# A change to a kernel

A Trainium2 kernel in raw Bass. Each change is traced through the code before it is run; then its result is given, and at the end why.

## The inputs

From the reference program:

~~~python
D_MODEL = 1024
BATCH = 1
SEQ = 128
DEPTH = 1
DEC_BATCH = 1
DEC_SEQ = 512
PAST_LEN = 128
GRID_W = 64
EPS = 1e-6
FOURIER_GROUPS = 8
FOURIER_GROUP_DIM = 128
FOURIER_DIM = FOURIER_GROUPS * FOURIER_GROUP_DIM
D_INNER = 2 * D_MODEL
HEAD_DIM = 64
N_HEADS = D_INNER // HEAD_DIM
N_GROUPS = 4
HEADS_PER_GROUP = N_HEADS // N_GROUPS
D_STATE = 128
GN = N_GROUPS * D_STATE
CONV_DIM = D_INNER + 2 * GN
CONV_W = 5
CHUNK = 128
COL_Z = FOURIER_DIM
COL_XBC = COL_Z + D_INNER
COL_DT = COL_XBC + CONV_DIM
COL_GATE = COL_DT + 2 * N_HEADS
D_IN_PROJ = COL_GATE + 2 * D_MODEL
PEER_HEADS = 8
N_KEYS = 128
N_EXPERTS = N_KEYS * N_KEYS
D_KEY = 256
HALF_KEY = D_KEY // 2
TOPK = 16
TOKEN_BLOCK = 128
kernel_name = 'hybrid_fnet_ssd_peer_diffusion_step'
_drawn_inputs = setup_inputs
def setup_inputs(seed: int = 0) -> dict:
    key = jax.random.key(seed)
    ks = jax.random.split(key, 32)
    f32 = jnp.float32
    nrm = lambda k, shape, s: jax.random.normal(k, shape, f32) * s
    dt0 = jnp.exp(jax.random.uniform(ks[14], (DEPTH, 2, N_HEADS), f32, np.log(1e-3), np.log(1e-1)))
    return {
        'x_prompt': nrm(ks[0], (BATCH, SEQ, D_MODEL), 1.0),
        'x_sample': nrm(ks[1], (DEC_BATCH, DEC_SEQ, D_MODEL), 1.0),
        'state_ssd': nrm(ks[2], (DEC_BATCH, DEPTH, 2, N_HEADS, HEAD_DIM, D_STATE), 0.1),
        'c': nrm(ks[3], (DEC_BATCH, D_MODEL), 1.0),
        'c_ctx': nrm(ks[4], (D_MODEL,), 1.0),
        'w_ada': nrm(ks[5], (DEPTH, D_MODEL, 6 * D_MODEL), 0.3 * D_MODEL ** -0.5),
        'b_ada': nrm(ks[6], (DEPTH, 6 * D_MODEL), 0.02),
        'norm_mix_pre': 1.0 + nrm(ks[7], (DEPTH, D_MODEL), 0.02),
        'norm_mix_post': 1.0 + nrm(ks[8], (DEPTH, D_MODEL), 0.02),
        'norm_ffn_pre': 1.0 + nrm(ks[9], (DEPTH, D_MODEL), 0.02),
        'norm_ffn_post': 1.0 + nrm(ks[10], (DEPTH, D_MODEL), 0.02),
        'w_in': nrm(ks[11], (DEPTH, D_MODEL, D_IN_PROJ), D_MODEL ** -0.5),
        'w_conv': nrm(ks[12], (DEPTH, CONV_W, CONV_DIM), CONV_W ** -0.5),
        'b_conv': nrm(ks[13], (DEPTH, CONV_DIM), 0.02),
        'a_log': jnp.log(jax.random.uniform(ks[15], (DEPTH, 2, N_HEADS), f32, 1.0, 16.0)),
        'dt_bias': dt0 + jnp.log(-jnp.expm1(-dt0)),
        'd_skip': 1.0 + nrm(ks[16], (DEPTH, 2, N_HEADS), 0.1),
        'ssd_norm': 1.0 + nrm(ks[17], (DEPTH, D_INNER), 0.02),
        'w_fourier': nrm(ks[18], (DEPTH, FOURIER_DIM, D_MODEL), FOURIER_DIM ** -0.5),
        'w_ssd_out': nrm(ks[19], (DEPTH, D_INNER, D_MODEL), D_INNER ** -0.5),
        'w_out': nrm(ks[20], (DEPTH, D_MODEL, D_MODEL), D_MODEL ** -0.5),
        'peer_query': nrm(ks[21], (DEPTH, D_MODEL, PEER_HEADS * D_KEY), D_MODEL ** -0.5),
        'peer_sub_keys': nrm(ks[22], (DEPTH, PEER_HEADS, 2, N_KEYS, HALF_KEY), HALF_KEY ** -0.5),
        'peer_u': nrm(ks[23], (DEPTH, N_EXPERTS, D_MODEL), D_MODEL ** -0.5),
        'peer_v': nrm(ks[24], (DEPTH, N_EXPERTS, D_MODEL), D_MODEL ** -0.5),
    }
def setup_inputs(seed=0):
    import zlib
    import numpy as np
    out = dict(_drawn_inputs(seed))
    spreads = {}
    factors = {'state_ssd': 3.555,
     'norm_mix_post': 4.766,
     'norm_ffn_post': 8.0,
     'd_skip': 2.868,
     'ssd_norm': 4.597}
    for name, (base, spread) in spreads.items():
        noise = np.random.default_rng([zlib.crc32(name.encode()), seed]).standard_normal(out[name].shape)
        drawn = base * np.exp(spread * noise) if base else spread * noise
        out[name] = __import__('jax').numpy.asarray(drawn.astype(out[name].dtype))
    for name, factor in factors.items():
        out[name] = (out[name] * factor).astype(out[name].dtype)
    return out
~~~

## The kernel

This version passes the check below. Parts that the changes do not touch are left out, as marked.

~~~python
from contextlib import ExitStack, contextmanager
import numpy as np
import concourse.bass as bass
from concourse import mybir
from concourse.bass import ds
F32 = mybir.dt.float32
BF16 = mybir.dt.bfloat16
U32 = mybir.dt.uint32
I32 = mybir.dt.int32
ACT = mybir.ActivationFunctionType
ALU = mybir.AluOpType
AX = mybir.AxisListType
P = 128
D = 1024
KT = D // P
# ... lines 16 to 21 left out
DI = HEADS * HD
# ... lines 23 to 27 left out
D_IN = COL_GATE + 2 * D
PH, TOPK, NKEY = 8, 16, 128
# ... lines 30 to 88 left out
def gates_before():
    at, done, s = {}, 0, 0
    places = [(name, i) for name in WITH if name[:2] != "WO" for i in range(4)]
    for name, i in places + [(name, i) for i in range(4) for name in ("WO0", "WO1")]:
        at[name, i] = []
        while done >= TOPK * (s + 1):
            at[name, i].append(s)
            s += 1
        done += WITH[name][i]
    return at, s, done
GATES, GATES_DONE, STEPS_DONE = gates_before()
PICKS = PH * TOPK
APART, WHOLE = (1, 2), (3, 4)
GATHERED = 3 * PICKS
U_SLOT = [k % 4 for k in range(PICKS + 32)] + [2 + k % 4 for k in range(PICKS + 32, GATHERED)]
V_SLOT = [k % 4 for k in range(GATHERED)]
def turns(slots):
    seen, number, before = {}, [], []
    for k, slot in enumerate(slots):
        before.append(seen.get(slot, (0, None))[1])
        seen[slot] = (seen.get(slot, (0, None))[0] + 1, k)
        number.append(seen[slot][0])
# ... lines 111 to 113 left out
APART_LEAD = 40
ASTEPS = 2 * PICKS + APART_LEAD
CTX_BESIDE = (5, 5, 5, 5, 4, 4, 0, 0)
APART_BESIDE = (0, 0, 0, 0, 0, 4, 8, 8)
APART_TOP_BESIDE = {3: 0, 5: 1, 7: 2}
APART_TOP_AT = {16 * n - 9: n for n in range(3, 2 * PH)}
APART_EARLY = 20
SOFTMAX_AT = 8
# ... lines 122 to 128 stand in the diff
NSLOT = 6
BLOCKS = ([("u", i) for i in FIRST_ORDER]
          + [blk for i in SECOND_ORDER for blk in (("v", i), ("u", HALF + i))]
          + [("v", HALF + i) for i in SECOND_ORDER])
B_SLOT = ([n % NSLOT for n in range(HALF)] + [n % NSLOT for n in range(2 * HALF)] + [n % NSLOT for n in range(HALF)])
B_TURN, B_BEFORE = turns(B_SLOT)
B_NUMBER = {blk: n for n, blk in enumerate(BLOCKS)}
U_ORDER = FIRST_ORDER + [HALF + i for i in SECOND_ORDER]
S_NUMBER = {i: n for n, i in enumerate(U_ORDER)}
def after_step(n):
# ... lines 139 to 146 stand in the diff
        step = after_step(n)
# ... lines 148 to 163 stand in the diff
BESIDE = {2: 3, 5: 4, 8: 5}
THIRDS = (0, 3, 6, KT)
COPY_AT = {u + 1: i for u, i in BESIDE.items()}
CONV_AT = {2: 2, 4: 3, 7: 4}
SILU_AT = {1: 0, 2: 1, 3: 2, 5: 3, 8: 4}
# ... lines 169 to 177 left out
class Chain:
    def __init__(self, eng, sem):
        self.eng, self.sem, self.n, self.marks = eng, sem, 0, 0
    def __call__(self, ins, wait=None):
        ins.then_inc(self.sem, 1)
        self.n, self.marks = self.n + 1, self.marks + 1
        if wait:
            wait(self.eng, self.sem, self.n)
        else:
            self.eng.wait_ge(self.sem, self.n)
    @contextmanager
    def loop(self, count, steps):
        start, before = self.n, self.marks
# ... lines 191 to 195 left out
def layer_kernel(nc, a, outs):
    y_out, st_out = outs
    with ExitStack() as ctx:
        def sb(name, shape, dt=F32):
            return ctx.enter_context(nc.sbuf_tensor(name, shape, dt))
        def sem(name):
            return ctx.enter_context(nc.semaphore(name))
        bank = [ctx.enter_context(nc.psum_tensor(f"bank{i}", [P, 512], F32)) for i in range(8)]
# ... lines 204 to 222 left out
        KB = 256
        arena = sb("arena", [P, 200 * KB])
        def at(kb, n):
            o = int(kb * KB)
            assert o + n <= 200 * KB, (kb, n)
            return arena[:, o:o + n]
# ... lines 229 to 235 left out
        x0 = at(92, NT * D).rearrange("p (t c) -> p t c", t=NT)
        pos0 = at(112, 4 * D).rearrange("p (t c) -> p t c", t=4)
        adar = at(52, 6 * D)
# ... lines 239 to 254 left out
        Us = [at(kb, NT * 512).rearrange("p (t c) -> p t c", t=NT) for kb in (92, 119.5)]
# ... lines 256 to 263 left out
        yTl = [at(kb, 4 * LAT).rearrange("p (k t) -> p k t", k=4) for kb in (158, 54, 64, 74)]
        a_c = at(186, D)
        a_l = at(142, 4 * D).rearrange("p (t c) -> p t c", t=4)
# ... lines 267 to 270 left out
        mix_c, x1_c, h2c = at(127.25, D), at(110, D), at(114, D)
        mix_l = at(68, 4 * D).rearrange("p (t c) -> p t c", t=4)
        x1_l = at(0, 4 * D).rearrange("p (t c) -> p t c", t=4)
        pos1 = at(142, 4 * D).rearrange("p (t c) -> p t c", t=4)
        rows = [[at(kb, D) for kb in two] for two in ((92, 84), (96, 88), (106, 158), (131.25, 162))]
        h2Tc = at(102, KT * P).rearrange("p (k t) -> p k t", k=KT)
        h2a = at(178, 2 * D).rearrange("p (t c) -> p t c", t=2)
        h2Tp = [at(kb, KT * 2 * P).rearrange("p (k t) -> p k t", k=KT) for kb in (52, 150)]
# ... lines 279 to 302 left out
        score_a = [at(kb, 2 * P) for kb in (*range(142, 150), *range(158, 162), 127.25, 128.25, 129.25, 130.25)]
        urow = [at(kb, D) for kb in (92, 96, 190, 194, 110, 114)]
        vrow = [at(kb, D) for kb in (166, 170, 174, 186)]
        pv_c, pv_a = at(135.25, D), [at(16, D), at(178, D)]
        tables_c = [at(125.75 + 0.5 * i, PICKS) for i in range(3)]
        tables_a = [at(kb, 2 * PICKS) for kb in (198, 199, 108)]
# ... lines 309 to 316 stand in the diff
            first = PICKS
            got = tables_c[which][:, n:n + count] if n < first else tables_a[which][:, n - first:n - first + count]
            return got.bitcast(I32) if which == 0 else got
        IDX, DTAB, WTAB = range(3)
        scratch = at(118, 6 * KB)
# ... lines 322 to 335 left out
        iota = shp[:, 6, :]
        S = {}
        def s(name):
            if name not in S:
                S[name] = sem(name)
            return S[name]
        NAMES = ("consts_in x_in pos_in w_free tm_full tm_free tr_full tr_free cond_ready ada_rows ada_done coef_ready "
                 "identb_ready x_ready ssq1 var1 std1 xn_ready wdt_in dt_full nega v_ready softp dA_ready cs_full "
                 "tmc_ready exps_ready tabs_ready ch_full ch_free conv_done silu_done cb_full cb_done h0_in "
                 "xd_ready st_full st_free cst_out eb_ready dAg_ready e_full e_done m_done yo_full y_full csb_ready csT_full csT_ready "
                 "y_free xD_ready d1_full d1_act d1_dve d2_act d2_full d2_free chm_in posm_in gt_used "
# ... lines 347 to 359 stand in the diff
        def wait_alone(eng, semaphore, value):
            eng.wait_ge(semaphore, value)
            if not isinstance(value, int):
                eng.sem_inc(s("waited"), 1)
        @block.sync
        def _(sp):
# ... lines 366 to 414 left out
            def slot_free(n):
# ... lines 416 to 421 left out
                elif name[0] == "Q":
                    sp.wait_ge(s("fq_full"), 8 * int(name[1]) + 8)
                elif who == "l" and name[:2] == "WO":
# ... lines 425 to 427 left out
            def load_tail(who, name):
# ... lines 429 to 431 left out
                src = {"Z": lambda: win[:, :, COL_Z + 512 * j:COL_Z + 512 * j + 512],
                       "FO": lambda: wf[:, :, wide],
                       "GA": lambda: win[:, :, COL_GATE + 512 * j:COL_GATE + 512 * j + 512],
                       "GB": lambda: win[:, :, COL_GATE + D + 512 * j:COL_GATE + D + 512 * j + 512],
# ... lines 436 to 469 left out
            def block_free(n):
                before = B_BEFORE[n]
                if before is None:
# ... lines 473 to 475 left out
                kind, i = BLOCKS[before]
                if kind == "u":
                    sp.wait_ge(s("s_full"), S_NUMBER[i] + 1)
                else:
                    sp.wait_ge(s("av_done"), i + 1)
            def load_block(n):
                kind, i = BLOCKS[n]
# ... lines 483 to 494 stand in the diff
        def _(pe):
            for nm in ("y_full",):
                pe.nop().then_inc(s(nm), 1)
            mm = nc.tensor.matmul
# ... lines 499 to 502 left out
            def ada_rows(n, slot, first=False):
# ... lines 504 to 507 left out
                for k in range(KT):
                    last = mm(bank[slot][0:2, :], cond[:, k, :], w[:, k, :], start=(k == 0), stop=(k == KT - 1))
# ... lines 510 to 520 left out
            def transpose_unit(u, blocks, bk=None):
                if not isinstance(u, int) or u >= 2:
                    pe.wait_ge(s("tr_free"), u - 1)
                b = bank[5 + (u % 2 if bk is None else bk)]
# ... lines 525 to 532 left out
            def xbc_tile(g, i, thirds=(0, 1, 2)):
# ... lines 534 to 542 left out
                for k in ks:
                    mm(bank[2][:, :], w[:, k, c0:c0 + P], hT[:, k, P:TOK], start=(k == 0), stop=(k == KT - 1),
# ... lines 545 to 547 left out
                for k in range(KT):
                    last = mm(bank[3][:, 0:P], w[:, k, c0:c0 + P], hT[:, k, 0:P],
# ... lines 550 to 557 left out
            for t in range(NT):
                for k in range(KT):
                    last = mm(bank[7][:, 64 * t:64 * t + 64], hT[:, k, t * P:(t + 1) * P], wdt[:, k, :],
# ... lines 561 to 565 left out
            for d in range(2):
                mm(b7[:, :, 32 * d:32 * d + 32], tri[d], dA[:, :, 32 * d:32 * d + 32], start=True, stop=True)
            mm(bank[0][:, 0:320], ones, dA.rearrange("p t h -> p (t h)"), start=True, stop=True).then_inc(s("cs_full"), 1)
            pe.wait_ge(s("identb_ready"), 1)
            def fourier_tile(q):
# ... lines 571 to 578 left out
                for k in range(KT):
                    last = mm(bank[2 + q % 2][:, :], hT[:, k, t * P:(t + 1) * P], w[:, k, :],
# ... lines 581 to 585 left out
            def scan_group(g, overlap):
# ... lines 587 to 598 left out
                for c in range(NT):
                    b = bank[4][:, c * P:(c + 1) * P] if c < 4 else bank[7][:, 0:P]
                    last = mm(b, BT[:, c * P:(c + 1) * P], CT[:, c * P:(c + 1) * P], start=True, stop=True)
                last.then_inc(s("cb_full"), 1)
                pe.wait_ge(s("tr_free"), g * XB_UNITS + T_XB + 7)
                for k, (d, c) in enumerate(STATES):
# ... lines 605 to 609 left out
                    mm(bank[k % 2][:, :], Btok[:, c, :], xd[:, k, :], start=True, stop=True).then_inc(s("st_full"), 1)
# ... lines 611 to 748 left out
            for j in range(4):
# ... lines 750 to 754 left out
                for i in range(4):
                    for k in range(KT):
                        last = mm(bank[j % 2][:, i * P:(i + 1) * P], w[:, k, i * P:(i + 1) * P], h2Tc[:, k, :],
# ... lines 758 to 760 left out
            for q4 in range(4):
                pe.wait_ge(s("ch_free"), 6 * NG + q4 + 1)
                for i in range(4):
                    hi = 4 * q4 + i
                    last = mm(bank[(2, 3, 4, 7)[q4]][:, i * P:(i + 1) * P], qTc[:, hi, :], keys[:, hi, :],
# ... lines 766 to 798 left out
            def out_of_tile(t):
                for j in range(2):
# ... lines 801 to 804 left out
                    for k in range(KT):
                        last = mm(bank[q % 5][:, :], rows_of(k), w[:, k, :], start=(k == 0), stop=(k == KT - 1))
# ... lines 807 to 818 left out
            def queries(half, pair):
# ... lines 820 to 826 left out
                for k in range(KT):
                    last = mm(bank[n % 4][:, 0:2 * P], w[:, k, c0:c0 + P], h2Tp[1 - pair][:, k, :],
                              start=(k == 0), stop=(k == KT - 1))
                last.then_inc(s("fq_full"), 1)
            def scores(h):
                for pair in range(2):
# ... lines 833 to 835 left out
                    for t in range(2):
                        for i in range(2):
                            last = mm(bank[4 + (2 * h + pair) % 4][:, (2 * t + i) * P:(2 * t + i + 1) * P],
# ... lines 839 to 856 left out
            def s_block(i):
                n, number = S_NUMBER[i], B_NUMBER["u", i]
                pe.wait_ge(b_in[B_SLOT[number]], 16 * B_TURN[number])
                if n >= 2:
                    pe.wait_ge(s("s_out"), n - 1)
                ut = blocks[B_SLOT[number]].rearrange("p (k j) -> p k j", k=KT)
                for k in range(KT):
                    last = mm(bank[4 + n % 2][:, 0:2 * P], ut[:, k, :], h2Tp[1][:, k, :], start=(k == 0), stop=(k == KT - 1))
                last.then_inc(s("s_full"), 1)
            def turn_tables():
                pe.wait_ge(s("gw_done"), 1)
                for w, table in enumerate((ij_w[0], ij_w[1], d_w)):
                    for t in range(2):
# ... lines 870 to 888 stand in the diff
                        last = mm(bank[2 * t + half][:, :], Aw[:, i % HALF, t * P:t * P + P], v[:, 512 * half:512 * half + 512],
                                  start=(i == 0), stop=(i == NKEY - 1), skip_group_check=True)
                last.then_inc(s("av_done"), 1)
            pe.wait_ge(s("fs_out"), 2 * PH)
            for n, i in enumerate(FIRST_ORDER):
                s_block(i)
                if n == 58:
# ... lines 896 to 909 stand in the diff
        def _(act):
            A = nc.scalar.activation
            ch = Chain(act, s("act"))
            act.wait_ge(s("consts_in"), 16 * len(CONSTS))
            A(cond[:], cond[:], ACT.Silu).then_inc(s("cond_ready"), 1)
            A(hrow[:, 0, :], hrow[:, 0, :], ACT.Exp).then_inc(s("nega"), 1)
            def take_ada(n):
                act.wait_ge(s("w_free"), n + 1)
                A(adar[0:2, 512 * n:512 * n + 512], bank[n % 2][0:2, :], ACT.Copy).then_inc(s("ada_rows"), 1)
# ... lines 919 to 921 left out
            for t in range(NT):
                act.wait_ge(s("x_ready"), t) if t else act.wait_ge(s("x_in"), 16 * NT)
                A(sq[:, t * D:(t + 1) * D], x0[:, t, :], ACT.Square, accum_out=stat[:, t:t + 1]).then_inc(s("ssq1"), 1)
# ... lines 925 to 938 left out
            def into_cin(g, i):
# ... lines 940 to 942 left out
                A(cin[:, i % 2, 2:130], bank[3][:, 0:P], ACT.Copy)
                A(cin[:, i % 2, 134:646], bank[2][:, :], ACT.Copy).then_inc(s("ch_free"), 1)
# ... lines 945 to 957 left out
            def take_fourier(q):
# ... lines 959 to 962 left out
                A(Us[j][:, t, :], bank[2 + q % 2][:, :], ACT.Copy).then_inc(s("tm_free"), 1)
            def scan_exps(g, overlap):
# ... lines 965 to 973 left out
                A(cbT[:, 0:4, :], bank[4][:, :].rearrange("p (t c) -> p t c", t=4), ACT.Copy)
                A(cbT[:, 4, :], bank[7][:, 0:P], ACT.Copy).then_inc(s("cb_done"), 1)
# ... lines 976 to 1010 left out
            def square(n, src, col, dst=None):
                if n >= 3:
                    act.wait_ge(s("sq_done"), n - 2)
                A(dump[n % 2] if dst is None else dst, src, ACT.Square, accum_out=stat[:, col:col + 1]).then_inc(s("sq_done"), 1)
# ... lines 1015 to 1020 left out
            def take_so(who, name):
                for i, t in enumerate(TILES[who]):
# ... lines 1023 to 1025 left out
                    take(Q[who, name] + i, gt[:, n % 4, 0:256], ACT.Copy, 256, scale=stat[:, 30 + t:31 + t])
# ... lines 1027 to 1041 left out
            def gates(item):
                act.wait_ge(s("u_used"), (item + 1) * TOPK)
                if item >= PH:
                    e, g_ = entries(DTAB, item * TOPK, TOPK), entries(WTAB, item * TOPK, TOPK)
                    A(e, e, ACT.Exp, accum_out=esum_a[:, item - PH:item - PH + 1])
                    A(g_, g_, ACT.Gelu_apprx_tanh).then_inc(s("ge_done"), 1)
                    return
                if item:
                    act.wait_ge(s("w_done"), item)
                A(ex, entries(DTAB, item * TOPK, TOPK), ACT.Exp, accum_out=esum)
                A(ge, dots[item % 2], ACT.Gelu_apprx_tanh).then_inc(s("ge_done"), 1)
# ... lines 1053 to 1058 left out
            def take_odd(f):
# ... lines 1060 to 1062 left out
                A(odds[f % 2], bank[f % 2][:, EVEN:LAT], ACT.Copy).then_inc(s("d2_act"), 1)
            for f in range(KT):
# ... lines 1065 to 1067 left out
                A(Pq[:, f % 2, 0:LAT], bank[5 + f % 2][:, :], ACT.Copy).then_inc(s("d1_act"), 1)
# ... lines 1069 to 1092 left out
            for i, t in enumerate(LAT4):
                take(Q["l", "FO0"] + i, a_out(t, slice(0, 512)), ACT.Copy)
            for j in range(4):
                act.wait_ge(s("ch_full"), 6 * NG + j + 1)
                A(qTc[:, 4 * j:4 * j + 4, :], bank[j % 2][:, :].rearrange("p (i t) -> p i t", i=4),
                  ACT.Copy).then_inc(s("ch_free"), 1)
            for u in range(4):
                act.wait_ge(s("sc_full"), u + 1)
                A(score_c[:, 512 * u:512 * u + 512], bank[(2, 3, 4, 7)[u]][:, :], ACT.Copy).then_inc(s("sc_free"), 1)
            for i, t in enumerate(LAT4):
                between("l", "FO1", i)
                take(Q["l", "FO1"] + i, a_out(t, slice(512, 1024)), ACT.Copy)
# ... lines 1105 to 1118 left out
            act.wait_ge(s("topk_done"), PH)
# ... lines 1120 to 1127 left out
            def take_h2(n):
                t = WO_ORDER[n]
                for h in range(2):
                    u = T_HL + 2 * n + h
                    act.wait_ge(s("tr_full"), u + 1)
                    A(h2Tp[t // 2 - (t % 2 == 0)][:, 4 * h:4 * h + 4, (t + 1) % 2 * P:((t + 1) % 2 + 1) * P],
                      bank[5 + u % 2][:, :].rearrange("p (k t) -> p k t", k=4), ACT.Copy).then_inc(s("tr_free"), 1)
# ... lines 1135 to 1148 left out
            def take_queries(half, pairs=(0, 1)):
                for pair in pairs:
# ... lines 1151 to 1154 left out
                    A(qTl[n % 8], bank[n % 4][:, 0:2 * P], ACT.Copy).then_inc(s("fq_out"), 1)
            def take_scores(h):
                act.wait_ge(s("fs_full"), 2 * h + 1)
                A(score_w[:, :, 256 * h:256 * h + 256], bank[4 + (2 * h) % 4][:, :].rearrange("p (t n) -> p t n", t=2),
                  ACT.Copy).then_inc(s("fs_out"), 1)
                act.wait_ge(s("fs_full"), 2 * h + 2)
                for t in range(2):
                    last = A(score_a[PH * t + h], bank[4 + (2 * h + 1) % 4][:, 256 * t:256 * t + 256], ACT.Copy)
                last.then_inc(s("fs_out"), 1)
            def tile_norm(n, src, out):
                ch(A(out, src, ACT.Square, accum_out=pstat[:, n, 0:1]))
                A(pstat[:, n, 1:2], pstat[:, n, 0:1], ACT.Sqrt, bias=eps[:], scale=1.0 / D).then_inc(s("pv_done"), 1)
# ... lines 1167 to 1176 left out
            for half in range(2, 2 * PH):
# ... lines 1178 to 1180 left out
                if half == 8:
                    for item in late:
                        gates(item)
            take_scores(PH - 1)
            def take_s(n, i):
                act.wait_ge(s("s_full"), n + 1)
                if i >= HALF:
                    act.wait_ge(s("av_done"), i - HALF + 1)
                elif i == 32:
                    act.wait_ge(s("topw_done"), 2 * PH)
                elif i == 48:
                    act.wait_ge(s("u_used"), PICKS + 30)
                A(Aw[:, i % HALF, :], bank[4 + n % 2][:, 0:2 * P], ACT.Gelu_apprx_tanh).then_inc(s("s_out"), 1)
            for n, i in enumerate(FIRST_ORDER):
                take_s(n, i)
                if n == 30:
                    act.wait_ge(s("vc_used"), PICKS)
                    tile_norm(0, pv_c, h2c)
# ... lines 1199 to 1201 left out
                for item in APART_GATES.get(("first", n), []):
                    gates(item)
                if n == 54:
                    store(0, 1)
            act.wait_ge(s("tw_full"), 1)
# ... lines 1207 to 1236 stand in the diff
            tile_norm(2, pv_a[1], scratch[:, 0:D])
            store(2, 3)
            act.wait_ge(s("av_done"), NKEY)
            for t in range(2):
                for half in range(2):
                    last = A(scratch[:, 512 * half:512 * half + 512], bank[2 * t + half][:, :], ACT.Square,
# ... lines 1243 to 1246 left out
            for t in range(2):
                act.wait_ge(s("pv_done"), 4 + t)
                A(pstat[:, 3 + t, 3:4], pstat[:, 3 + t, 1:2], ACT.Sqrt, bias=eps[:], scale=1.0 / D).then_inc(s("pv_done"), 1)
# ... lines 1250 to 1252 left out
        def _(pool):
            TT = nc.gpsimd.tensor_tensor
            with pool.Fori(0, NG) as g:
# ... lines 1256 to 1258 left out
                for k, (d, c) in enumerate(STATES):
                    if k < 4:
                        wait_alone(pool, s("tr_free"), g * XB_UNITS + T_XB + TURN.index(c) + 1)
                    TT(xd[:, k, :].rearrange("p (r w) -> p r w", r=HG), x8[c],
                       dtd[:, c, ds(g * HG + 32 * d, HG)].unsqueeze(2).broadcast_to([P, HG, HD]),
                       ALU.mult).then_inc(s("xd_ready"), 1)
                def decay_dt(u):
# ... lines 1266 to 1268 left out
                    TT(eb, eb, dt_[:, c, ds(g * HG + 32 + 4 * hq, 4)].unsqueeze(2).broadcast_to([P, 4, P]),
                       ALU.mult).then_inc(s("eb_ready"), 1)
                def x_skip(c):
                    wait_alone(pool, s("y_free"), g * NT + c + 1)
                    TT(xD.rearrange("p (r w) -> p r w", r=HG), x8[c],
                       dsum[:, ds(g * HG, HG)].unsqueeze(2).broadcast_to([P, HG, HD]),
                       ALU.mult).then_inc(s("xD_ready"), 1)
# ... lines 1276 to 1279 left out
            def u_row(k):
                if U_BEFORE[k] is not None:
# ... lines 1282 to 1285 left out
            def v_row(k):
                if V_BEFORE[k] is not None:
                    pool.wait_ge(s("vc_used"), V_BEFORE[k] + 1)
# ... lines 1289 to 1292 left out
            for j in range(CSTEPS):
                if j < PICKS:
                    if j % TOPK == 0:
                        pool.wait_ge(s("topk_done"), j // TOPK + 1)
# ... lines 1297 to 1301 left out
            asteps = iter(range(ASTEPS))
            def rows_of_apart(n):
                for _ in range(n):
                    j = next(asteps, None)
                    if j is None:
                        return
                    if j < 2 * PICKS:
                        if j % TOPK == 0:
                            pool.wait_ge(s("topk_done"), PH + j // TOPK + 1)
                        if j == 32:
                            pool.wait_ge(s("out_done"), 16)
# ... lines 1313 to 1326 stand in the diff
                dve.nop().then_inc(s(nm), 1)
            V = nc.vector
            TT, TS, STT, CP = V.tensor_tensor, V.tensor_scalar, V.scalar_tensor_tensor, V.tensor_copy
            ch = Chain(dve, s("dve"))
            def rstd(cols, n, std_sem, var_sem, turn=1):
                TS(cols, cols, 1.0 / n, EPS, ALU.mult, ALU.add).then_inc(s(var_sem), 1)
# ... lines 1333 to 1344 left out
            rstd(stat[:, 0:NT], D, "std1", "var1")
            ch(V.reciprocal(stat[:, 0:NT], stat[:, 0:NT]))
            dve.wait_ge(s("x_ready"), NT - 1)
            for t in range(NT):
                TS(x0[:, t, :], x0[:, t, :], stat[:, t:t + 1], None, ALU.mult).then_inc(s("xn_ready"), 1)
            dve.wait_ge(s("ada_done"), 1)
            ch(TT(mod[:], bank[7][:, 0:96].rearrange("p (m c) -> p m c", c=2),
                  adab[:].unsqueeze(2).broadcast_to([P, 48, 2]), ALU.add))
            for i, (m, n) in enumerate(((SC1, 0), (SC2, 2))):
                STT(scl[:, i], mod[:, m * 8:m * 8 + 8, :], 1.0, norms[:, n, :].unsqueeze(2).broadcast_to([P, KT, 2]),
                    ALU.add, ALU.mult)
            for i, (m, n) in enumerate(((GA1, 1), (GA2, 3))):
                last = TT(scl[:, 2 + i], mod[:, m * 8:m * 8 + 8, :], norms[:, n, :].unsqueeze(2).broadcast_to([P, KT, 2]),
                          ALU.mult)
            last.then_inc(s("coef_ready"), 1)
            dve.wait_ge(s("coef_ready"), 1)
            for t in range(NT):
                who = 1 if t else 0
                for h in range(2):
                    u = T_NORM1 + 2 * t + h
                    dve.wait_ge(s("tr_full"), u + 1)
                    for i in range(4):
                        k = 4 * h + i
                        last = TS(hT[:, k, t * P:(t + 1) * P], bank[5 + u % 2][:, i * P:(i + 1) * P],
                                  scl[:, 0, k, who:who + 1], mod[:, SH1 * 8 + k, who:who + 1], ALU.mult, ALU.add)
# ... lines 1370 to 1375 left out
            all5 = lambda r: r.unsqueeze(1).broadcast_to([P, NT, 64])
            ch(TT(v, b7, all5(hrow[:, 1, :]), ALU.add))
            STT(tmp, v, -1.0, v, ALU.mult, ALU.min).then_inc(s("v_ready"), 1)
            TS(dt_, v, 0.0, None, ALU.max)
            ch(TS(hrow[:, 0, :], hrow[:, 0, :], -1.0, None, ALU.mult))
            dve.wait_ge(s("softp"), 1)
            ch(TT(dt_, dt_, tmp, ALU.add))
            TT(dA, dt_, all5(hrow[:, 0, :]), ALU.mult).then_inc(s("dA_ready"), 1)
            dve.wait_ge(s("cs_full"), 1)
            ch(TS(ncs, b7, -1.0, None, ALU.mult))
# ... lines 1386 to 1395 left out
            TT(dtd, dt_, tmp, ALU.mult).then_inc(s("tabs_ready"), 1)
# ... lines 1397 to 1400 left out
            def convolve(g, i):
# ... lines 1402 to 1407 left out
                ch(TS(o, cin[:, i % 2, 0:644], w(0), convb[:, ds(tile, 1)], ALU.mult, ALU.add))
                for k in range(1, TAPS):
                    last = STT(o, cin[:, i % 2, k:k + 644], w(k), o, ALU.mult, ALU.add)
# ... lines 1411 to 1413 left out
            def scan_group(g, overlap):
# ... lines 1415 to 1426 left out
                per_head = lambda table, c, d: table[:, c, ds(g * HG + 32 * d, HG)].unsqueeze(2).broadcast_to([P, HG, HD])
                dve.wait_ge(s("h0_in"), g * 32 + 32)
                dve.wait_ge(s("tr_free"), g * XB_UNITS + T_XB + 7)
                for k, (d, c) in enumerate(STATES):
                    if c:
# ... lines 1432 to 1434 left out
                        ch(TT(r8(there), r8(here), per_head(ecd, c, d), ALU.mult))
# ... lines 1436 to 1456 left out
                for u in range(2 * NT):
# ... lines 1458 to 1465 left out
                    TT(Mm[:, u % 2], ef, cbT[:, c, :].unsqueeze(1).broadcast_to([P, 4, P]),
                       ALU.mult).then_inc(s("m_done"), 1)
# ... lines 1468 to 1481 left out
            def times_z(who, j):
                for i, t in enumerate(TILES[who]):
# ... lines 1484 to 1486 left out
                    TT(yy, yy, gt[:, n % 4, :], ALU.mult).then_inc(s("gt_used"), 1)
                    beside(who, f"Z{j}", i)
            def times_ga(who, j):
                for i, t in enumerate(TILES[who]):
# ... lines 1491 to 1493 left out
                    TT(ao, ao, gt[:, n % 4, :], ALU.mult).then_inc(s("gt_used"), 1)
# ... lines 1495 to 1516 left out
            def rstd(cols, n, turn):
                TS(cols, cols, 1.0 / n, EPS, ALU.mult, ALU.add).then_inc(s("var"), 1)
                dve.wait_ge(s("std"), turn)
                ch(V.reciprocal(cols, cols))
            def rstd_y(first, end, turn):
# ... lines 1522 to 1524 left out
                TS(cols, cols, 1.0 / DI, EPS, ALU.mult, ALU.add).then_inc(s("var"), 1)
# ... lines 1526 to 1546 left out
            def top(item):
# ... lines 1548 to 1578 left out
                else:
                    STT(entries(IDX, item * TOPK, TOPK), pick[:, 0:16], float(NKEY), pick[:, 16:32],
                        ALU.mult, ALU.add).then_inc(s("topk_done"), 1)
            def u_dot(k):
                item, m = divmod(k, TOPK)
# ... lines 1584 to 1586 left out
                V.tensor_tensor_reduce(out=urow[slot], in0=urow[slot], in1=h2c if item < PH else h2a[:, item // PH - 1, :],
                                       scale=1.0, scalar=0.0, op0=ALU.mult, op1=ALU.add, accum_out=to).then_inc(s("u_used"), 1)
            def weights(item):
                dve.wait_ge(s("ge_done"), item + 1)
                if item < PH:
                    ch(V.reciprocal(erec, esum))
                    STT(entries(WTAB, item * TOPK, TOPK), ge, erec, ex, ALU.mult, ALU.mult).then_inc(s("w_done"), 1)
# ... lines 1594 to 1597 left out
            def v_add(k):
# ... lines 1599 to 1601 left out
                if k % PICKS == 0:
                    TS(pv, vrow[slot], w, None, ALU.mult).then_inc(s("vc_used"), 1)
                else:
                    dve.wait_ge(s("vc_used"), k)
                    STT(pv, vrow[slot], w, pv, ALU.mult, ALU.add).then_inc(s("vc_used"), 1)
# ... lines 1607 to 1617 left out
            def context_steps(n):
                for _ in range(n):
                    j = next(steps, None)
                    if j is not None:
# ... lines 1622 to 1709 left out
            asteps = iter(range(ASTEPS))
            def apart_steps(n):
                for _ in range(n):
                    j = next(asteps, None)
                    if j is None:
                        return
                    if j < 2 * PICKS:
                        u_dot(PICKS + j)
                    if j >= APART_LEAD:
                        if j % TOPK == APART_LEAD % TOPK:
                            weights(PH + (j - APART_LEAD) // TOPK)
                        v_add(PICKS + j - APART_LEAD)
                    if j in APART_TOP_AT:
                        if APART_TOP_AT[j] == NORM_TOPS - PH:
                            dve.wait_ge(s("pv_done"), 2)
                        top(PH + APART_TOP_AT[j])
                    if j == RESULT_1_AT:
                        result(1, pv_a[0], row(3, 1), 2, 1)
            def result(t, pv, gain, done, n):
                dve.wait_ge(s("pv_done"), done)
                ch(V.reciprocal(pstat[:, n, 2:3], pstat[:, n, 1:2]))
                ch(STT(pv, pv, pstat[:, n, 2:3], gain, ALU.mult, ALU.mult))
                TT(x1(t), pv, x1(t), ALU.add).then_inc(s("out_ready"), 1)
            def weigh_whole():
                dve.wait_ge(s("ew_done"), 1)
                by_head = d_w.rearrange("p t (h k) -> p (t h) k", h=PH)
# ... lines 1736 to 1770 stand in the diff
                top(4 * PH + h)
                context_steps(CTX_BESIDE[h])
                if h in APART_TOP_BESIDE:
                    top(PH + APART_TOP_BESIDE[h])
                apart_steps(APART_BESIDE[h])
            result(0, pv_c, row(3, 0), 1, 0)
            apart_steps(SOFTMAX_AT)
# ... lines 1778 to 1786 stand in the diff
                dve.wait_ge(s("pv_done"), 3 + t)
                n = t
                ch(V.reciprocal(pstat[:, n, 2:3], pstat[:, n, 3:4]))
                for half in range(2):
                    part = slice(512 * half, 512 * half + 512)
                    ch(STT(pv_a[0][:, part], bank[2 * (t - 3) + half][:, :], pstat[:, n, 2:3], row(3, 1)[:, part],
                           ALU.mult, ALU.mult))
                TT(x1(t), pv_a[0], x1(t), ALU.add).then_inc(s("out_ready"), 1)
def shape_constants():
# ... lines 1796 to 1803 left out
    sel = np.where((i[:, None] < 96) & (i[:, None] % HEADS == np.arange(HEADS)[None, :]), -1.0, 0.0).astype(f)
    shp[:, 4] = np.where(i[:, None] <= i[None, :], 0, NEG)
    shp[:, 5] = np.where(i[:, None] >= i[None, :], 0, NEG)
# ... lines 1807 to 1810 left out
    quarter = D // 4
# ... lines 1812 to 1839 left out
def kernel(**inputs):
# ... lines 1841 to 1844 left out
    args = {k: nc.dram_tensor(f"in_{k}", v.shape, mybir.dt.from_np(v.dtype), kind="ExternalInput").ap()
            for k, v in arrays.items()}
    outs = (nc.dram_tensor("y_out", (TOK, D), F32, kind="ExternalOutput").ap(),
            nc.dram_tensor("state_out", (2, P, DI), F32, kind="ExternalOutput").ap())
# ... lines 1849 to 1851 left out
    return (y[0:P].reshape(1, P, D), y[P:].reshape(1, LAT, D),
            np.ascontiguousarray(st.transpose(0, 2, 1)).reshape(1, 1, 2, HEADS, HD, P))
~~~

## The check

Each version is built for the chip and then run in the instruction-level simulator with its race detector on. The run must end, and the outputs must be finite and agree with the reference within bounds. A version can fail by a data race, a semaphore race, a deadlock, NaN or inf, wrong values, a read of memory that it has not written, or a refusal by the build. The simulator fills memory that was never written with NaN and refuses most reads of bytes that still belong to an earlier tile. The race detector takes semaphore waits and drains, with what follows from them, as order. Queue order serves between TensorE's matmuls and transposes, except in the row-tile case below; on another engine it does not order a compute instruction's write after an earlier compute instruction's read, whatever the distance. It also counts as data races, when nothing orders them, two engines on one PSUM bank and 32-partition quadrant, reads included; two matmuls from different row tiles of one tiling mode into one bank and quadrant; and two Pool instructions in which different Q7 cores both read or both write the same 16 partitions, the cores being counted from each operand's start partition. A wait on an engine's compute instruction covers its earlier compute instructions. Most reads of SBUF or PSUM bytes last written under another tensor's name are refused, padding included.

## Change 1, to the kernel above

~~~diff
--- before.py
+++ after.py
@@ -122,7 +122,7 @@
 UNITS = 32
 UNIT = 8
 APART_BUILD = [int(u % 8 in (1, 4, 7)) for u in range(UNITS)]
-APART_BETWEEN = 112
+APART_BETWEEN = 104
 HALF = NKEY // 2
 FIRST_ORDER = list(range(0, 32)) + list(range(56, 64)) + list(range(32, 56))
 SECOND_ORDER = list(range(HALF))
@@ -139,8 +139,7 @@
     return 16 * n + 24
 START_1 = sum(APART_BESIDE) + APART_EARLY
 START_BETWEEN = START_1 + sum(APART_BUILD)
-START_2 = START_BETWEEN + APART_BETWEEN
-START_LAST = START_2 + sum(APART_BUILD)
+START_LAST = START_BETWEEN + APART_BETWEEN
 def gates_of_apart():
     at = {}
     for n in range(2 * PH):
@@ -148,16 +147,24 @@
         if step < START_1:
             where = ("first", 52 + 2 * n)
         elif step < START_BETWEEN:
-            where = ("build", 0, (step - START_1) * UNITS // sum(APART_BUILD))
-        elif step < START_2:
+            where = ("build", (step - START_1) * UNITS // sum(APART_BUILD))
+        elif step < START_LAST:
             where = ("between", (step - START_BETWEEN) * HALF // APART_BETWEEN)
-        elif step < START_LAST:
-            where = ("build", 1, (step - START_2) * UNITS // sum(APART_BUILD))
         else:
             where = ("last",)
         at.setdefault(where, []).append(PH + n)
     return at
 APART_GATES = gates_of_apart()
+GROUPS, IN_GROUP = 8, 2 * P // 8
+CHUNK = 4
+MULT_LAG = 20
+def mults_at():
+    at = {}
+    for n in range(HALF):
+        at.setdefault(START_BETWEEN + (MULT_LAG + n) * APART_BETWEEN // HALF, []).append(n)
+    return at
+MULTS_AT = mults_at()
+PAIRS = ((6, 7), (0, 1), (2, 3))
 NORM_STEP = max(PICKS + APART_LEAD, START_LAST)
 NORM_TOPS = PH + min(n for j, n in APART_TOP_AT.items() if j > NORM_STEP)
 RESULT_1_AT = NORM_STEP + 8
@@ -309,8 +316,11 @@
         ij_w = [at(kb, 2 * PICKS).rearrange("p (t n) -> p t n", t=2) for kb in (109, 139.25)]
         d_w = at(140.25, 2 * PICKS).rearrange("p (t n) -> p t n", t=2)
         turned_w = at(131.25, 3 * 2 * P).rearrange("p (w t) -> p w t", w=3)
-        hot_i = [at(134.25 + 2 * i, UNIT * HALF).rearrange("p (t i) -> p t i", t=UNIT) for i in range(2)]
+        hot_i = [at(kb, UNIT * P).rearrange("p (t i) -> p t i", t=UNIT) for kb in (134.25, 118)]
         hot_j = [at(36 + 4 * i, UNIT * P).rearrange("p (t j) -> p t j", t=UNIT) for i in range(2)]
+        staged = [at(20 + 8 * i, HALF * IN_GROUP).rearrange("p (i t) -> p i t", i=HALF) for i in range(2)]
+        gates_in = [at(131.25 + 4 * i, GROUPS * CHUNK * IN_GROUP).rearrange("p (g i t) -> p g i t", g=GROUPS, i=CHUNK)
+                    for i in range(2)]
         blocks = [at(20 + 4 * i, D) for i in range(NSLOT)]
         Aw = at(44, HALF * 2 * P).rearrange("p (i t) -> p i t", i=HALF)
         def entries(which, n, count=1):
@@ -347,13 +357,16 @@
                  "sq_done var std rstdy row_full row_free x1c_in x1_in pos1_in x1_done h2_ready "
                  "keys_in keys_l_in fq_full fq_out fs_full fs_out sc_full sc_free topk_done topw_done ge_done w_done u_used "
                  "vc_used pv_done out_ready out_done ew_done gw_done tw_full tw_out ieq_done ihot_done jhot_done "
-                 "g_full g_done s_full s_out av_done dve act waited")
+                 "g_full g_done gs_staged gm_done s_full s_out av_done dve act waited")
         for nm in NAMES.split():
             s(nm)
         w_in = [sem("w_slot0_in"), sem("w_slot1_in")]
         u_in = [sem(f"u_slot{i}_in") for i in range(6)]
         v_in = [sem(f"v_slot{i}_in") for i in range(4)]
+        staged_out = [sem(f"staged_slot{i}_out") for i in range(2)]
+        gates_sem = [sem(f"gates_slot{i}_in") for i in range(2)]
         b_in = [sem(f"block_slot{i}_in") for i in range(NSLOT)]
+        gates_far = nc.dram_tensor("gates_far", (GROUPS, P, HALF * IN_GROUP), F32).ap()
         block = ctx.enter_context(nc.Block())
         win = a["w_in"].rearrange("(k p) n -> p k n", p=P)
         CONSTS = ["shp", "sel", "cond", "ada_b", "norms", "ssd_norm", "conv_w", "conv_b", "a_log", "dt_bias", "d_skip"]
@@ -483,12 +496,33 @@
                 block_free(n)
                 if HALF <= n < HALF + NSLOT and B_SLOT[n] >= 4:
                     sp.wait_ge(s("g_full"), UNITS)
-                if 3 * HALF <= n < 3 * HALF + NSLOT and B_SLOT[n] >= 4:
-                    sp.wait_ge(s("g_full"), 2 * UNITS)
                 src = a["peer_ut"][i] if kind == "u" else a["peer_v"][NKEY * i:NKEY * i + NKEY, :]
                 sp.dma_start(blocks[B_SLOT[n]], src).then_inc(b_in[B_SLOT[n]], 16)
-            for n in range(len(BLOCKS)):
+            far = gates_far.rearrange("g p (i t) -> p g i t", i=HALF)
+            def load_gates(c):
+                if c >= 2:
+                    sp.wait_ge(s("gm_done"), CHUNK * (c - 1))
+                sp.dma_start(gates_in[c % 2], far[:, :, CHUNK * c:CHUNK * c + CHUNK, :]).then_inc(gates_sem[c % 2], 16)
+            for n in range(HALF):
                 load_block(n)
+            for q in range(GROUPS):
+                sp.wait_ge(s("gs_staged"), 4 * q + 4)
+                sp.dma_start(gates_far[q], staged[q % 2].rearrange("p i t -> p (i t)")).then_inc(staged_out[q % 2], 16)
+            for q in range(2):
+                sp.wait_ge(staged_out[q], 8 * GROUPS)
+            chunks = iter(range(HALF // CHUNK))
+            for n in range(HALF, len(BLOCKS)):
+                load_block(n)
+                passed = (n - HALF) // 2 if n < 3 * HALF else HALF + (n - 3 * HALF) // 2
+                if n == HALF + NSLOT:
+                    load_gates(next(chunks))
+                    load_gates(next(chunks))
+                if n % 2 and passed >= MULT_LAG + 7 and (passed - MULT_LAG - 7) % CHUNK == 0:
+                    c = next(chunks, None)
+                    if c is not None:
+                        load_gates(c)
+            for c in chunks:
+                load_gates(c)
             sp.wait_ge(s("out_done"), 16 * NT)
             sp.wait_ge(s("cst_out"), NG * 32 + 16)
         @block.tensor
@@ -870,19 +904,21 @@
                         last = nc.tensor.transpose(bank[6 + w // 2][:, (2 * w + t) % 4 * P:((2 * w + t) % 4 + 1) * P],
                                                    table[:, t, :], ident)
                 last.then_inc(s("tw_full"), 1)
-            def build_unit(g, u):
-                n = UNITS * g + u
-                pe.wait_ge(s("ihot_done"), n + 1)
-                pe.wait_ge(s("jhot_done"), n + 1)
-                if n >= 2:
-                    pe.wait_ge(s("g_done"), n - 1)
+            def build_unit(u):
+                pe.wait_ge(s("ihot_done"), u + 1)
+                pe.wait_ge(s("jhot_done"), u + 1)
+                if u >= 3:
+                    pe.wait_ge(s("g_done"), 2 * (u - 2))
+                    pe.wait_ge(s("gs_staged"), u - 2)
                 for t in range(UNIT):
-                    last = mm(bank[6 + u % 2][:, HALF * t:HALF * t + HALF], hot_j[u % 2][:, t, :], hot_i[u % 2][:, t, :],
-                              start=True, stop=True)
+                    last = mm(bank[PAIRS[u % 3][t // 4]][:, P * (t % 4):P * (t % 4) + P], hot_j[u % 2][:, t, :],
+                              hot_i[u % 2][:, t, :], start=True, stop=True)
                 last.then_inc(s("g_full"), 1)
             def v_block(i):
                 number = B_NUMBER["v", i]
                 pe.wait_ge(b_in[B_SLOT[number]], 16 * B_TURN[number])
+                if i >= HALF:
+                    pe.wait_ge(s("gm_done"), i - HALF + 1)
                 v = blocks[B_SLOT[number]]
                 for t in range(2):
                     for half in range(2):
@@ -896,14 +932,12 @@
                     turn_tables()
             pe.wait_ge(s("tw_out"), 1)
             for u in range(UNITS):
-                build_unit(0, u)
-            pe.wait_ge(s("g_done"), UNITS)
+                build_unit(u)
+            pe.wait_ge(s("g_done"), 2 * UNITS)
+            pe.wait_ge(s("gs_staged"), UNITS)
             for i in SECOND_ORDER:
                 v_block(i)
                 s_block(HALF + i)
-            for u in range(UNITS):
-                build_unit(1, u)
-            pe.wait_ge(s("g_done"), 2 * UNITS)
             for i in SECOND_ORDER:
                 v_block(HALF + i)
         @block.scalar
@@ -1207,30 +1241,30 @@
             A(turned_w[:, 0:2, :], bank[6][:, :].rearrange("p (w t) -> p w t", w=2), ACT.Copy)
             A(turned_w[:, 2, :], bank[7][:, 0:2 * P], ACT.Copy).then_inc(s("tw_out"), 1)
             act.wait_ge(s("tw_out"), 1)
-            def weigh_i(g, u):
-                act.wait_ge(s("ieq_done"), UNITS * g + u + 1)
-                for t in range(UNIT):
-                    one = hot_i[u % 2][:, t, :]
-                    last = A(one, one, ACT.Copy, scale=turned_w[:, 2, UNIT * u + t:UNIT * u + t + 1])
-                last.then_inc(s("ihot_done"), 1)
+            def take_gates(u):
+                if u >= 8 and u % 4 == 0:
+                    act.wait_ge(staged_out[u // 4 % 2], 16 * (u // 8))
+                for q in range(2):
+                    act.wait_ge(s("g_done"), 2 * u + q + 1)
+                    t0 = (UNIT * u + 4 * q) % IN_GROUP
+                    last = A(staged[u // 4 % 2][:, :, t0:t0 + 4],
+                             bank[PAIRS[u % 3][q]][:, :].rearrange("p (t i) -> p i t", t=4)[:, HALF:, :], ACT.Copy)
+                last.then_inc(s("gs_staged"), 1)
             for u in range(UNITS):
-                weigh_i(0, u)
-                for item in APART_GATES.get(("build", 0, u), []):
+                take_gates(u)
+                for item in APART_GATES.get(("build", u), []):
                     gates(item)
             for n, i in enumerate(SECOND_ORDER):
                 take_s(HALF + n, HALF + i)
                 for item in APART_GATES.get(("between", n), []):
                     gates(item)
-            for u in range(UNITS):
-                weigh_i(1, u)
-                for item in APART_GATES.get(("build", 1, u), []):
-                    gates(item)
-            act.wait_ge(s("vc_used"), 2 * PICKS)
-            act.wait_ge(s("topk_done"), NORM_TOPS)
-            tile_norm(1, pv_a[0], scratch[:, 0:D])
             for n, item in enumerate(APART_GATES.get(("last",), [])):
                 gates(item)
-                if n == 1:
+                if n == 0:
+                    act.wait_ge(s("vc_used"), 2 * PICKS)
+                    act.wait_ge(s("topk_done"), NORM_TOPS)
+                    tile_norm(1, pv_a[0], scratch[:, 0:D])
+                if n == 2:
                     store(1, 2)
             act.wait_ge(s("vc_used"), 3 * PICKS)
             act.wait_ge(s("topk_done"), 3 * PH)
@@ -1313,14 +1347,28 @@
                         u_row(PICKS + j)
                     if j >= APART_LEAD:
                         v_row(PICKS + j - APART_LEAD)
-            def build(g):
-                for u in range(UNITS):
-                    rows_of_apart(APART_BUILD[u])
             rows_of_apart(START_1)
-            build(0)
-            rows_of_apart(APART_BETWEEN)
-            build(1)
-            rows_of_apart(ASTEPS)
+            pool.wait_ge(s("tw_out"), 1)
+            def weigh_i(u):
+                pool.wait_ge(s("ieq_done"), u + 1)
+                TT(hot_i[u % 2], hot_i[u % 2],
+                   turned_w[:, 2, UNIT * u:UNIT * u + UNIT].unsqueeze(2).broadcast_to([P, UNIT, P]),
+                   ALU.mult).then_inc(s("ihot_done"), 1)
+            def gate_block(n):
+                pool.wait_ge(s("s_out"), HALF + n + 1)
+                pool.wait_ge(gates_sem[n // CHUNK % 2], 16 * (n // CHUNK // 2 + 1))
+                part = Aw[:, n, :].rearrange("p (g t) -> p g t", g=GROUPS)
+                TT(part, part, gates_in[n // CHUNK % 2][:, :, n % CHUNK, :], ALU.mult).then_inc(s("gm_done"), 1)
+            weigh_i(0)
+            weigh_i(1)
+            for u in range(UNITS):
+                rows_of_apart(APART_BUILD[u])
+                if u + 2 < UNITS:
+                    weigh_i(u + 2)
+            for j in range(START_BETWEEN, ASTEPS):
+                rows_of_apart(1)
+                for n in MULTS_AT.get(j, []):
+                    gate_block(n)
         @block.vector
         def _(dve):
             for nm in ("y_free",):
@@ -1736,35 +1784,31 @@
                 ch(V.tensor_reduce(sums_w, by_head, AX.X, ALU.add))
                 ch(V.reciprocal(sums_w, sums_w))
                 TT(by_head, by_head, sums_w.unsqueeze(2).broadcast_to([P, 2 * PH, TOPK]), ALU.mult).then_inc(s("gw_done"), 1)
-            def equal_i(g, u):
-                n = UNITS * g + u
-                if n >= 2:
-                    dve.wait_ge(s("g_full"), n - 1)
-                TT(hot_i[u % 2], iota[:, HALF * g:HALF * g + HALF].unsqueeze(1).broadcast_to([P, UNIT, HALF]),
-                   turned_w[:, 0, UNIT * u:UNIT * u + UNIT].unsqueeze(2).broadcast_to([P, UNIT, HALF]),
-                   ALU.is_equal).then_inc(s("ieq_done"), 1)
-                if u < 2:
-                    dve.wait_ge(s("s_full"), HALF * (g + 1))
-                    if g:
-                        dve.wait_ge(s("av_done"), HALF * g)
-                TT(hot_j[u % 2], iota.unsqueeze(1).broadcast_to([P, UNIT, P]),
-                   turned_w[:, 1, UNIT * u:UNIT * u + UNIT].unsqueeze(2).broadcast_to([P, UNIT, P]),
-                   ALU.is_equal).then_inc(s("jhot_done"), 1)
-            def gate_unit(g, u):
-                n = UNITS * g + u
-                dve.wait_ge(s("g_full"), n + 1)
+            def equal(u):
+                if u >= 2:
+                    dve.wait_ge(s("g_full"), u - 1)
+                for w, hot, done in ((0, hot_i, "ieq_done"), (1, hot_j, "jhot_done")):
+                    if w and u < 2:
+                        dve.wait_ge(s("s_full"), HALF)
+                    TT(hot[u % 2], iota.unsqueeze(1).broadcast_to([P, UNIT, P]),
+                       turned_w[:, w, UNIT * u:UNIT * u + UNIT].unsqueeze(2).broadcast_to([P, UNIT, P]),
+                       ALU.is_equal).then_inc(s(done), 1)
+            def gate_unit(u):
+                dve.wait_ge(s("g_full"), u + 1)
                 if u == 0:
-                    dve.wait_ge(s("s_out"), HALF + HALF * g)
-                part = Aw[:, :, UNIT * u:UNIT * u + UNIT]
-                TT(part, part, bank[6 + u % 2][:, :].rearrange("p (t i) -> p i t", t=UNIT), ALU.mult).then_inc(s("g_done"), 1)
-            def build(g):
-                equal_i(g, 0)
-                equal_i(g, 1)
+                    dve.wait_ge(s("s_out"), HALF)
+                for q in range(2):
+                    part = Aw[:, :, UNIT * u + 4 * q:UNIT * u + 4 * q + 4]
+                    TT(part, part, bank[PAIRS[u % 3][q]][:, :].rearrange("p (t i) -> p i t", t=4)[:, 0:HALF, :],
+                       ALU.mult).then_inc(s("g_done"), 1)
+            def build():
+                equal(0)
+                equal(1)
                 for u in range(UNITS):
                     apart_steps(APART_BUILD[u])
-                    gate_unit(g, u)
+                    gate_unit(u)
                     if u + 2 < UNITS:
-                        equal_i(g, u + 2)
+                        equal(u + 2)
             context_steps(4)
             for h in range(PH):
                 top(3 * PH + h)
@@ -1778,9 +1822,7 @@
             weigh_whole()
             apart_steps(APART_EARLY - SOFTMAX_AT)
             dve.wait_ge(s("tw_out"), 1)
-            build(0)
-            apart_steps(APART_BETWEEN)
-            build(1)
+            build()
             apart_steps(ASTEPS)
             result(2, pv_a[1], row(3, 1), 3, 2)
             for t in WHOLE:
~~~

### Trace

1. The hunks, in order.
 - Constants: `APART_BETWEEN` is 104, `START_2` goes, and `GROUPS`, `IN_GROUP`, `CHUNK`, `MULT_LAG`, `MULTS_AT` and `PAIRS` are added.
 - Buffers: `hot_i` becomes 4 KiB at 134.25 and 118; `staged` is 20 to 36; `gates_in` is 131.25 to 139.25.
 - Semaphores and DRAM: `gs_staged`, `gm_done`, `staged_out`, `gates_sem` and DRAM `gates_far`.
 - Sync: stores staged gates, then loads them by chunks; the second `g_full` wait goes.
 - Tensor: one build, 128 wide, over three bank pairs.
 - Scalar: `take_gates` replaces `weigh_i`; `tile_norm(1)` moves.
 - Pool: `weigh_i` and `gate_block`.
 - Vector: `equal`, `gate_unit`, `build`.

2. Step numbers. `START_1` = 20 + 20 = 40; `sum(APART_BUILD)` = 12; `START_BETWEEN` = 52; `START_LAST` = 156. `NORM_STEP` = max(168, 156) = 168, so `NORM_TOPS` = 8 + 12 = 20, because 16·12 − 9 = 183 is the first top step past 168. `RESULT_1_AT` = 176. `MULTS_AT` runs from j = 84 (n = 0) to j = 186 (n = 63), below `ASTEPS` = 296, so all 64 blocks are multiplied.

3. PSUM in the build. Unit u uses `PAIRS[u % 3]`. Unit 3 reuses (6, 7) and waits g_done ≥ 2 and gs_staged ≥ 1, which are unit 0's two Vector reads and its Scalar read. Unit 31 waits 58 and 29, covering unit 28. Can Vector and Scalar meet in one bank? `act.wait_ge(s("g_done"), 2 * u + q + 1)` comes before each Scalar read, so that bank's Vector read has completed.

4. Banks 0 to 3 held queries. `pe.wait_ge(s("fs_out"), 2 * PH)` is a wait on Scalar score copies that come after its query copies, and so covers them. Before `v_block`, `g_done` ≥ 64 and `gs_staged` ≥ 32 release all six banks. Each matmul is a whole group with `start=True`; the Trainium skill's PSUM page says the flag clears bits and not data, so four outputs in one bank stand.

5. Shapes. Bank "p (t i) -> p i t" with t = 4 gives [128, 128, 4]; rows 0:64 match the `Aw` slice [128, 64, 4], and rows 64: match the `staged` slice. t0 for u = 5, q = 1 is 44 % 32 = 12, right for group 1. In `gate_block`, 256 columns split as 8 by 32, matching `gates_in[:, :, n % 4, :]`. Far group g holds tokens 32g to 32g+31. The order Gelu, then gate, is kept. Pool operands are all SBUF, so they are legal.

6. `staged` overlies block slots 0 to 3, and `hot_j` slots 4 and 5. Vector waits `s_full` ≥ 64 before `hot_j`; Scalar's first `staged` write follows g_done and therefore that wait. Sync loads blocks 64 onward only after both `staged_out` reach 64 = 4 DMAs × 16. A `staged` slot is rewritten at u = 8 after 16, and at u = 24 after 48. This also orders the DRAM reads after the writes.

7. `gates_in` overlies `turned_w` (131.25 to 134.25) and `hot_i[0]`. The first chunks follow gs_staged = 32, hence g_full = 32, hence the last Pool and Vector users. Chunk c waits gm_done ≥ 4(c − 1), all blocks of chunk c − 2. Pool reads chunk c at `gates_sem[c % 2]` ≥ 16(c // 2 + 1), and no later DMA on that slot starts before, so its increments cannot mix.

8. Does the Sync stream deadlock on `gm_done`? Chunk c ≥ 2 is fetched at passed = 19 + 4c. It needs gate_block(4c − 5), at j = 52 + 1.625(15 + 4c). For c = 2 that is j = 89; Vector needs gates of items through 11, issued at "between" 12, while loads through 27 are already out. For c = 11, j = 147 against passed 63 likewise clears. For c = 15, n = 223, its slot needs av_done 90, hence gm_done 26, already available from earlier chunks. Chunks 2 to 15 all fall inside the loop.

9. Pool in the build. `weigh_i(u + 2)` needs `equal(u + 2)`, after Vector's `gate_unit(u)`; Vector's row step at u needs Pool's row at u, which is issued before that weigh. The two advance alternately. Gates for item 9 sit at build unit 0 and need only u_used = 160, step 31.

10. The tail. Scalar's first "last" item is 17 (u_used 288, j = 159); then vc_used 256 and topk_done 20 both come at j = 167. Vector waits for pv_done 2 at j = 176. `store(1, 2)` comes after gates needing j = 191; its waits are left out, but the result at j = 176 precedes that. No cycle appears.

11. `Aw` in the second half: Scalar writes after av_done n + 1, Pool waits s_out 64 + n + 1, and PE waits gm_done i − 63. Every read has its writer waited for.

12. `hot_i[1]` at 118 to 122 lies in `scratch[:, 0:D]`. Do tops run in the build? Tops fall at j = 39 and 55, and the build covers 40 to 51, so no. Scalar's `tile_norm` already overwrites exactly these bytes while `esum_a` is live, so lasting tables cannot be there.

13. Is `equal(1)`'s write ordered after the last reads of top(11) at j = 39? Its final `STT` reads `pick`; earlier steps would be covered by chained waits. Between it and `equal(1)`, the waits are `tw_out` and `s_full`, whose chain goes back to gw_done (j = 28 before it) and u_used 158, neither reaching j = 39. If `pick` lay in those 4 KiB, this would be a write after an unordered read. The place of `pick` and the body of `top` are left out, so nothing printed shows an overlap.

14. Weighing. Banks, staging, chunking and step order close by printed waits. The riskiest new access is `hot_i[1]` over `scratch`: afterwards, `dve.wait_ge(s("g_full"), u + 1)` at u = 31 closes it toward later tops; beforehand, the top's unseen tail remains the only open point. The forecast is a pass, with a data race as the alternative.

Verdict before the run: it passes the check (chance of passing: 66 in 100).

### Result

The version passed the check. It also gave the right result on a Trainium2 chip.

## Why change 1 passed

A near version failed with a data race:

~~~text
PsumBankConflict: PSUM bank conflict (core 0): DVE READ(bank6) and the earlier Activation READ(bank6) both use PSUM bank 6, partitions 0-31, and nothing orders them: the earlier instruction is Activation instruction #763 and engine DVE is only synchronized with Activation instructions through #762.
Prior Instruction I-8026 : ACT Activation wait:S[g_full]>=1 out=[dt.float32@arena_set+5120:[[51200, 128], [32, 64], [1, 4]]] in=[dt.float32@bank6_set+64:[[512, 128], [1, 64], [128, 4]], 0, 1, 0] func=ActivationFunctionType.Copy 
[cut]
~~~

From that version to this one (the hunks that bear on the fault; 3 others are left out):

~~~diff
--- before.py
+++ after.py
@@ -907,5 +909,5 @@
                 pe.wait_ge(s("jhot_done"), u + 1)
                 if u >= 3:
-                    pe.wait_ge(s("g_done"), u - 2)
+                    pe.wait_ge(s("g_done"), 2 * (u - 2))
                     pe.wait_ge(s("gs_staged"), u - 2)
                 for t in range(UNIT):
@@ -932,5 +934,5 @@
             for u in range(UNITS):
                 build_unit(u)
-            pe.wait_ge(s("g_done"), UNITS)
+            pe.wait_ge(s("g_done"), 2 * UNITS)
             pe.wait_ge(s("gs_staged"), UNITS)
             for i in SECOND_ORDER:
@@ -1241,8 +1243,8 @@
             act.wait_ge(s("tw_out"), 1)
             def take_gates(u):
-                act.wait_ge(s("g_full"), u + 1)
                 if u >= 8 and u % 4 == 0:
-                    act.wait_ge(s("gs_out"), 16 * (u // 4 - 1))
+                    act.wait_ge(staged_out[u // 4 % 2], 16 * (u // 8))
                 for q in range(2):
+                    act.wait_ge(s("g_done"), 2 * u + q + 1)
                     t0 = (UNIT * u + 4 * q) % IN_GROUP
                     last = A(staged[u // 4 % 2][:, :, t0:t0 + 4],
@@ -1798,6 +1800,6 @@
                 for q in range(2):
                     part = Aw[:, :, UNIT * u + 4 * q:UNIT * u + 4 * q + 4]
-                    last = TT(part, part, bank[PAIRS[u % 3][q]][:, :].rearrange("p (t i) -> p i t", t=4)[:, 0:HALF, :], ALU.mult)
-                last.then_inc(s("g_done"), 1)
+                    TT(part, part, bank[PAIRS[u % 3][q]][:, :].rearrange("p (t i) -> p i t", t=4)[:, 0:HALF, :],
+                       ALU.mult).then_inc(s("g_done"), 1)
             def build():
                 equal(0)
~~~

The easiest place to break was the shared read of the six build banks. Each unit's gates land in two PSUM banks, and two engines read each: Vector takes `[:, 0:HALF, :]` in `gate_unit`, Scalar takes `[:, HALF:, :]` in `take_gates`.

The deciding rule is that two engines may not use one bank and quadrant unordered, reads included, even at disjoint columns. The message applies it. The Trainium skill's PSUM page also states it, with measurements on trn2.

Here Scalar waits `act.wait_ge(s("g_done"), 2 * u + q + 1)`, and each of Vector's two `TT` increments `g_done`. Scalar therefore enters bank `PAIRS[u % 3][q]` after Vector has left it. Vector returns to that bank three units later through `g_full`, behind PE's waits for `2 * (u - 2)` and `u - 2`.

In the near version both engines waited merely for `g_full`. The message shows this: I-8026 carries `wait:S[g_full]>=1`, reads bank6 and writes arena offset 5120 (20 KiB, `staged[0]`), while DVE is synchronized with Activation only through #762. One `g_done` per unit also gave Scalar no signal between the two banks; with two, PE's counts double, to `2 * UNITS` at the end.

The trace in hindsight. The deciding step is 3: it asks whether Vector and Scalar can meet in one bank and closes it with the `g_done` wait. Step 14 nevertheless names `hot_i[1]` over `scratch` as the riskiest access, not the bank sharing.

Step 4's order of Scalar score copies after query copies rests partly on left-out lines, as do step 12's inference about `esum_a`, step 10's `store` and step 13's place of `pick`. The pass settles step 13's doubt for the checker: no race was reported there. Step 7 omits that `pv_c` covers 135.25 to 139.25, exactly `gates_in[1]`; `result(0, pv_c, row(3, 0), 1, 0)` precedes the build on Vector, and the pass reports no race there.

To carry over. When a change makes a second engine read part of a matmul's PSUM bank, check that a semaphore orders the two readers bank by bank; a common wait on the matmul does not, even for disjoint columns.
